# A change to a kernel

A Trainium2 kernel in Tile. Each change is traced through the code before it is run; then its result is given, and at the end why.

## The inputs

From the reference program:

~~~python
D_MODEL = 1024
BATCH = 1
SEQ = 256
DEPTH = 2
N_A_LAYERS = DEPTH // 2
N_B_LAYERS = DEPTH - N_A_LAYERS
HEAD_DIM = 64
N_HEADS_A = D_MODEL // HEAD_DIM
WIDTH_A = N_HEADS_A * HEAD_DIM
DECAY_LORA = 64
ICLR_LORA = 64
N_HEADS_B = D_MODEL // HEAD_DIM
WIDTH_B = N_HEADS_B * HEAD_DIM
MOBA_BLOCK = 256
MOBA_TOPK = 3
QUERY_CHUNK = 16
ROPE_THETA = 500000.0
ROPE_DIM = HEAD_DIM // 4
RMS_EPS = 1e-6
GN_EPS = 64e-5
NEG = -1e30
DEPTH_2 = 1
N_META = 16
EPS = 1e-6
BLOCK = 128
D_RNN = D_MODEL
RG_BLOCKS = 8
RG_BS = D_RNN // RG_BLOCKS
CONV_W = 4
RG_C = 8.0
MLA_HEADS = 16
Q_LORA = 384
KV_LORA = 256
QK_NOPE = 64
QK_ROPE = 32
V_DIM = 64
ROPE_BASE = 10000.0
PEER_HEADS = 8
PEER_NKEYS = 128
PEER_EXPERTS = PEER_NKEYS * PEER_NKEYS
PEER_QDIM = 256
PEER_TOPK = 16
IN_SIZES = (D_RNN, D_RNN, Q_LORA, KV_LORA, QK_ROPE, D_MODEL, D_MODEL)
IN_SPLITS = tuple(int(s) for s in np.cumsum(IN_SIZES)[:-1])
D_IN = int(sum(IN_SIZES))
_drawn_inputs = setup_inputs
def setup_inputs(seed=0):
    out = dict(first_inputs(seed))
    for name, value in second_inputs(seed + 1).items():
        if name != "x":
            out[name + "_2"] = value
    return out
def setup_inputs(seed=0):
    import zlib
    import numpy as np
    out = dict(_drawn_inputs(seed))
    spreads = {}
    factors = {'gn_w_a': 3.192,
     'gn_b_a': 3.029,
     'norm_kv': 5.745,
     'k_norm': 6.43,
     'norm_b': 5.958,
     'q_norm_b': 8.0,
     'norm1_g_2': 15.472,
     'rg_ba_2': 64.0,
     'rg_bx_2': 64.0,
     'q_norm_g_2': 34.015,
     'kv_norm_g_2': 41.901,
     'norm2_g_2': 121.979,
     'final_g_2': 183.979,
     'conv_b_2': 8.0}
    for name, (base, spread) in spreads.items():
        noise = np.random.default_rng([zlib.crc32(name.encode()), seed]).standard_normal(out[name].shape)
        drawn = base * np.exp(spread * noise) if base else spread * noise
        out[name] = jnp.asarray(drawn.astype(out[name].dtype))
    for name, factor in factors.items():
        out[name] = (out[name] * factor).astype(out[name].dtype)
    return out
~~~

## The kernel

This version passes the check below. Parts that the changes do not touch are left out, as marked.

~~~python
import math
from contextlib import ExitStack, nullcontext
from itertools import chain, cycle, zip_longest
import numpy as np
import concourse.bass as bass
import concourse.tile as tile
from concourse import mybir
from concourse._compat import with_exitstack
F32 = mybir.dt.float32
F32R = mybir.dt.float32r
F16 = mybir.dt.float16
U32 = mybir.dt.uint32
# ... lines 13 to 17 left out
P = 128
D = 1024
KT = D // P
T = 256
META = 16
TM = T + META
H = 16
HD = 64
CH = 64
NCH = T // CH
GW = 256
B = CH // 2
NU = 8
NB = H * NCH // 2
EXPMH = math.exp(-0.5)
TILES = ((0, P), (P, P))
TILESM = ((META, P), (META + P, P), (0, META))
DEBUG = None
# ... lines 36 to 44 stand in the diff
FB = 99
WU = 10
COLS = ["norm_a", "mu0", "mu1", "mu2", "mu3", "mu4", "mu5", "w0", "a0", "kk", "ka", "rk",
        "norm_kv", "norm_b", "norm1", "cw0", "cw1", "cw2", "cw3", "cb", "rg_ba", "rg_bx",
        "lam", "norm2"]
CIDX = {n: i for i, n in enumerate(COLS)}
def dump(tc, name, ap, dtype=F32):
    if DEBUG is None:
# ... lines 53 to 56 left out
class Ctx:
    pass
def hi_lo(nc, xh, xl, x, engine=None):
    nc.scalar.activation(xh, x, AF.Copy)
    return (engine or nc.vector).tensor_sub(xl, x, xh.bitcast(F32)).ins
def load_group(g, w, cols=GW, kt=KT, after=None):
    nc = g.nc
    wh = g.wsp.tile([P, kt, cols], F32R, tag="wh", name="wh")
    wl = g.wsp.tile([P, kt, cols], F32R, tag="wl", name="wl")
    step = min(kt, D // cols)
    for k in range(0, kt, step):
        ks = slice(k, min(kt, k + step))
        raw = g.wraw.tile([P, step, cols], F32, tag="raw", name="raw")[:, 0:ks.stop - k]
        nc.sync.dma_start(raw, w[:, ks])
# ... lines 71 to 91 stand in the diff
    return mm3(
        g.nc, out,
        lambda k: (xh[:, k, t0:t0 + nt], xl[:, k, t0:t0 + nt]),
        lambda k: (wh[:, k, :], wl[:, k, :]), kt)
def token_sums(nc, out, ones, sq, tiles, first, last):
    for j, (t0, nt) in enumerate(tiles):
        nc.tensor.matmul(out[0:nt, j:j + 1], sq[:, t0:t0 + nt], ones[:, 0:1], start=(first and j == 0), stop=last,
                         skip_group_check=True)
def rms_cols(g, pool, pst, squares, tiles, tag):
    nc = g.nc
    for i, sq in enumerate(squares):
        token_sums(nc, pst, g.ones, sq, tiles, i == 0, i == len(squares) - 1)
    m, y = (pool.tile([P, len(tiles)], F32, tag=tag + u, name=u) for u in ("ms", "rs"))
    whole = sum(nt == P for _, nt in tiles)
# ... lines 106 to 112 left out
def cols_to_rows(g, pool, ps, y, tiles, tag, bank="sm", bufs=2):
    pr = ps.tile([P, 512], F32, tag=bank, name="prow")
    for j, (t0, nt) in enumerate(tiles):
        dg = pool.tile([P, T], F32, tag=tag, name="dg", bufs=bufs)
# ... lines 117 to 120 left out
    V = nc.vector
    nc.scalar.activation(y, m, AF.Abs_reciprocal_sqrt)
    for _ in range(2):
# ... lines 124 to 126 left out
def residual_proj(g, ps, w_dram, zh, zl, xt, off=0, tag="mm"):
    def bank():
        return ps.tile([P, 512], F32, tag=tag, name="por")
# ... lines 130 to 144 left out
        xv = xt[:, 2 * q + f:2 * q + f + n, :]
        g.nc.vector.tensor_add(xv, xv, pv[:, f:f + n])
    g.next.tiles(2 * q)
def z_transposed(g, ps, z, zh, zl, q, tt, tag="sm", scale=1.0):
# ... lines 149 to 156 left out
def layer_a(g, a, xt, pxi, following):
    tc, nc = g.tc, g.nc
    V, S, G, PE = nc.vector, nc.scalar, nc.gpsimd, nc.tensor
    with ExitStack() as ctx:
        px = ctx.enter_context(tc.tile_pool(name="a_x", bufs=1))
# ... lines 162 to 183 left out
        r.psi = ctx.enter_context(tc.tile_pool(name="a_psi", bufs=1, space=PSUM, reuse_waits="tile"))
        r.pp = ctx.enter_context(tc.tile_pool(name="a_pp", bufs=1, space=PSUM, reuse_waits="tile"))
        ps = ctx.enter_context(tc.tile_pool(name="a_mm", bufs=2, space=PSUM, reuse_waits="tile"))
        pk = ctx.enter_context(tc.tile_pool(name="a_k", bufs=1, side="right", reuse_waits="tile"))
        r.pe = c_e.enter_context(tc.tile_pool(name="a_e", bufs=1, side="right"))
        turn = cycle(range(4))
# ... lines 190 to 194 left out
        pf = c_f.enter_context(tc.tile_pool(name="a_front", bufs=1, reuse_waits="tile"))
        hp = pf.tile([P, KT, T + 1], F32, tag="hp", name="hp")
        V.memset(hp[:, :, 0:1], 0.0)
        xx = pf.tile([P, KT, T], F32, tag="xx", name="xx")
        warm = ps.tile([P, 512], F32, tag="mm", name="warm")
        def warm_up(n, by):
            for _ in range(n):
                PE.matmul(warm[:, 0:P], g.ones, by, start=True, stop=True)
        warm_up(12, g.ones)
        for k in range(0, KT, 2):
            S.activation(xx[:, k:k + 2, :], xt[:, k:k + 2, :], AF.Square)
            if 0 < k < KT - 2:
                V.tensor_add(xx[:, k:k + 2, :], xx[:, k:k + 2, :], xx[:, k - 2:k, :])
        V.tensor_add(xx[:, KT - 4, :], xx[:, KT - 4, :], xx[:, KT - 3, :])
# ... lines 209 to 216 stand in the diff
        rb = cols_to_rows(g, pf, ps, rs, TILES, "xi", "mm", 4)[:, 0:T]
        warm_up(WU, xx[:, KT - 1, 0:P])
        seen = set()
        def normed(k):
            if k not in seen:
# ... lines 222 to 250 stand in the diff
            S.activation(dst[:, 2 * q:2 * q + 2, :], p.rearrange("p (f t) -> p f t", f=2), AF.Copy)
        def first_two(dst, x):
# ... lines 253 to 275 stand in the diff
                                    lambda k: [t[:, k, :] for t in x])
            S.activation(r.kr[:, 1, 2 * q:2 * q + 2, :], p.rearrange("p (f t) -> p f t", f=2), AF.Copy)
        def tok(name, q, x, put):
            w = load_group(g, a[name][q])
            p = ps.tile([P, 512], F32, tag="mm", name="pt")
            for tt in range(2):
                yield from in_parts(p[:, tt * GW:(tt + 1) * GW], lambda k: [t[:, k, tt * P:(tt + 1) * P] for t in x],
                                    lambda k: [t[:, k, :] for t in w])
            put(q, p)
        def value(q, p):
            S.activation(r.gt[:, q].rearrange("p t c -> p (t c)"), p, AF.Copy)
        def spread(q):
            for par in range(2):
                r0 = par * 64
                S.activation(r.vu[r0:r0 + 64, 4 * q:4 * q + 4, par::2, :].rearrange("p h c d -> p c h d"),
                             r.gt[r0:r0 + 64, q].rearrange("p t (h d) -> p t h d", h=4), AF.Copy)
        def gate(q, p):
            pv = p.rearrange("p (t c) -> p t c", t=2)
# ... lines 294 to 316 stand in the diff
        def place(q):
            return pxi.tile([P, 4, NCH, 2, CH], F32, tag=("xih", "xil")[q % 2], name="am")
        ams = [place(0), place(1)]
        def scores(q):
            gr[q] = Ctx()
            gr[q].am = ams.pop(0) if ams else place(q)
            yield from products(g, r, q, kb[q], gr[q].am, nb)
        def keys(q):
            kb[q] = yield from prep(g, r, q)
        def main():
            yield from keys(0)
            for q in range(4):
                for _ in zip_longest(scores(q), keys(q + 1) if q < 3 else ()):
                    yield
        kb = {}
        run([query(0, x)])
        def values():
            for q in range(4):
# ... lines 335 to 346 stand in the diff
        pv = ctx.enter_context(tc.tile_pool(name="a_v", bufs=1, side="right", reuse_waits="tile"))
        r.vu = pv.tile([P, H, NCH, HD], F32, name="vu")
        r.rr = pv.tile([P, NB, 2, B], F32, name="rr")
# ... lines 350 to 356 stand in the diff
        for q in range(4):
            spread(q)
        c_f.close()
        po = ctx.enter_context(tc.tile_pool(name="a_o", bufs=1, reuse_waits="tile"))
        r.p3 = ctx.enter_context(tc.tile_pool(name="a_3", bufs=2, reuse_waits="tile"))
# ... lines 362 to 364 left out
        def steps(q0, c, n):
# ... lines 366 to 376 left out
        def gated():
            for q in range(4):
                yield from tok("wa_g", q, xg, gate)
                with tc.issue_after(r.pow) if r.pow else nullcontext():
# ... lines 381 to 387 stand in the diff
        def outs(q0, tt):
            if not zs:
                zs.append(1)
                r.zh = pxi.tile([P, KT, T], F32R, tag="xih", name="zh")
                r.zl = pxi.tile([P, KT, T], F32R, tag="xil", name="zl")
            with tc.issue_after(r.gated), tc.issue_after(r.chain):
# ... lines 394 to 400 left out
        def out_proj(q, k0):
            g.lo = (V, V) if k0 else (G, V)
            wh, wl = load_group(g, a["wa_o"][q][:, k0:k0 + 4], kt=4)
            if q not in pw:
                pw[q] = r.pp.tile([P, 512], F32, tag=f"p{q}", name="po") if q < 2 else \
                    ps.tile([P, 512], F32, tag="mm", name="po")
            for f in range(2):
                n = 0
                for k in range(4):
                    hi, lo = (t[:, k, f * P:(f + 1) * P] for t in (wh, wl))
# ... lines 411 to 427 left out
        g.lo = G, V
# ... lines 429 to 436 left out
        g.next = following()
# ... lines 438 to 440 left out
        g.lo = V, V
def key_norms(g, r, ps, pool):
    nc = g.nc
    V, S, PE = nc.vector, nc.scalar, nc.tensor
    pn = ps.tile([P, 512], F32, tag="mm", name="pn")
    for k in range(KT):
        sq = pool.tile([P, T], F32, tag=("sg", "aa")[k % 2], name="ksq")
# ... lines 448 to 452 left out
def prep(g, r, q):
    nc, pe = g.nc, r.pe
    V, S, G, PE = nc.vector, nc.scalar, nc.gpsimd, nc.tensor
# ... lines 456 to 462 left out
    sg, aa = et("sg"), et("aa")
# ... lines 464 to 470 left out
        S.activation(dst, dst, AF.Identity, scale=0.5, bias=r.half)
    yield
    sc, sp, spp = et("sc"), et("sp"), et("spp")
# ... lines 474 to 483 left out
    S.activation(gs, gs, AF.Exp, scale=-EXPMH)
    G.tensor_mul(r.gm[:, 2 * q:2 * q + 2], gs[:, :, :, None].to_broadcast([P, 2, NCH - 1, 2]),
                 g.sel2[:, None, None, :].to_broadcast([P, 2, NCH - 1, 2]))
    S.activation(e2, sp, AF.Exp, scale=EXPMH)
    S.activation(e0, spp, AF.Exp, scale=-EXPMH)
    S.activation(e1, sp, AF.Exp, scale=-EXPMH)
# ... lines 490 to 513 left out
    for tt in range(2):
# ... lines 515 to 520 left out
def run(steps, turns=True):
    for _ in zip_longest(*steps) if turns else chain(*steps):
# ... lines 523 to 525 left out
    V, S, PE = nc.vector, nc.scalar, nc.tensor
    for h in range(4):
        f, hp = h // 2, (h % 2) * 64
# ... lines 529 to 549 left out
    V, S = nc.vector, nc.scalar
# ... lines 551 to 557 left out
        parts = []
        for n, cols in enumerate((slice(j + 1, cut), slice(cut, B)) if j < B - HALF else (slice(j + 1, B),)):
            w = cols.stop - cols.start
            t = pf.tile([P, 2 * T], F32, tag="xi", name="t", bufs=4)[:, 0:j * w].rearrange("p (i c) -> p i c", i=j)
            V.tensor_mul(t, nt[:, j, 0:j, None].to_broadcast([P, j, w]), x[:, j:j + 1, cols].to_broadcast([P, j, w]))
            parts.append((t, cols))
        for t, cols in parts:
# ... lines 565 to 576 left out
    S, PE = nc.scalar, nc.tensor
    am = gr[q].am
    y = r.p3.tile([P, NU, B], F32, tag="y", name="y")
    py, px = (r.psi.tile([P, 512], F32, tag=f"i{q % 2}", name="pi")[:, 0:NU * B].rearrange("p (u s) -> p u s", u=NU)
              for _ in range(2))
    at = [(64 - par * 64, h, 2 * cp + par, h * 2 + cp) for h in range(4) for cp in range(2) for par in range(2)]
# ... lines 583 to 595 left out
    nc, p3 = g.nc, r.p3
    V, S, G, PE = nc.vector, nc.scalar, nc.gpsimd, nc.tensor
# ... lines 598 to 603 left out
        return pool.tile([P, 512], F32, tag=tag, name="pl")
# ... lines 605 to 644 left out
    G = g.nc.gpsimd
# ... lines 646 to 651 left out
    for tt in range(2):
# ... lines 653 to 661 left out
    V, S, G = g.nc.vector, g.nc.scalar, g.nc.gpsimd
    def small(tag):
        return r.p3.tile([P, 8], F32, tag=tag, name=tag, bufs=4)
    yv = py.rearrange("p (h d) -> p h d", h=8)
    st, mn, vr, va, rs = (small(u) for u in ("st", "mn", "vr", "va", "rsy"))
# ... lines 667 to 677 left out
    V = g.nc.vector
# ... lines 679 to 682 left out
class Scaled:
    def __init__(self, g, pool, x, col, n, tags):
        self.g, self.x, self.col = g, x, col
        self.pair = tuple(pool.tile([P, KT, n], F32R, tag=t, name=t) for t in tags[0:2])
        self.sq = pool.tile([P, KT, n], F32, tag=tags[2], name="sq") if len(tags) > 2 else None
    def tiles(self, k0):
        g, nc = self.g, self.g.nc
        for k in range(k0, k0 + 2):
            x, (xh, xl) = self.x[:, k, :], (t[:, k, :] for t in self.pair)
            self.last = nc.scalar.activation(xh, x, AF.Copy, scale=g.col(self.col, k)).ins
            nc.vector.scalar_tensor_tensor(xl, x, g.col(self.col, k), xh.bitcast(F32), ALU.mult, ALU.subtract)
        if self.sq is not None:
            sq = self.sq[:, k0:k0 + 2, :]
            nc.scalar.activation(sq, self.x[:, k0:k0 + 2, :], AF.Square)
            if k0:
                nc.gpsimd.tensor_add(sq, sq, self.sq[:, k0 - 2:k0, :])
    def whole(self):
        for k in range(0, KT, 2):
            self.tiles(k)
        return self
def side_by_side(nc, outs, stat, mov, order=None):
    for ks, which in order or ((range(KT), range(len(outs))),):
        for k in ks:
            for i in which:
                out, fresh = outs[i]
                (sh, sl), (mh, ml) = stat(k, i), mov(k, i)
                for n, (m, v) in enumerate(((sh, mh), (sh, ml), (sl, mh))):
                    last = nc.tensor.matmul(out, m, v, start=(k == n == 0 and fresh), stop=(k == KT - 1 and n == 2),
                                            skip_group_check=True)
    return last.ins
def halves(p):
    return [(p[:, f * T:(f + 1) * T], f == 0) for f in range(2)]
def layer_b(g, a, xt, pxi, following):
    tc, nc, g.ahead = g.tc, g.nc, 0
    V, S, G, PE = nc.vector, nc.scalar, nc.gpsimd, nc.tensor
    with ExitStack() as ctx:
        ps = ctx.enter_context(tc.tile_pool(name="b_ps", bufs=2, space=PSUM, reuse_waits="tile"))
        px = ctx.enter_context(tc.tile_pool(name="b_x", bufs=1, reuse_waits="tile"))
        p2 = ctx.enter_context(tc.tile_pool(name="b_2", bufs=2, reuse_waits="tile"))
# ... lines 722 to 729 left out
        first = ps.tile([P, 512], F32, tag="mm", name="pj")
        done = side_by_side(nc, halves(first), lambda k, tt: [t[:, k, tt * P:(tt + 1) * P] for t in xkv],
                            lambda k, tt: [t[:, k, :] for t in w])
        first, after = [(first, done)], [g.next.last]
        rs = rms_cols(g, px, ps.tile([P, 512], F32, tag="sm", name="pst"), [g.next.sq[:, k, :] for k in (KT - 2, KT - 1)], TILES, "n")
        xb = Scaled(g, pxi, xt, "norm_b", T, ("xih", "xil")).whole().pair
        g.ahead = 30
        zh = pxi.tile([P, KT, T], F32R, tag="xih", name="zh")
        zl = pxi.tile([P, KT, T], F32R, tag="xil", name="zl")
# ... lines 739 to 742 left out
            p = ps.tile([P, 512], F32, tag="mm", name="pj")
# ... lines 744 to 751 left out
            sq = p2.tile([P, 2, GW], F32, tag="sq", name="sq")
            S.activation(sq, t, AF.Square)
            ss = p2.tile([P, 8], F32, tag="ss", name="ss")
# ... lines 755 to 771 left out
            pt = ps.tile([P, 512], F32, tag="sm", name="pt")
# ... lines 773 to 807 left out
                pS = ps.tile([P, 512], F32, tag="sc", name="pS")
# ... lines 809 to 823 left out
                pp = ps.tile([P, 512], F32, tag="sm", name="pp")
# ... lines 825 to 845 left out
        for _ in projections(0, group):
# ... lines 847 to 851 left out
        g.next = following()
# ... lines 853 to 855 left out
    V, G = nc.vector, nc.gpsimd
# ... lines 857 to 862 left out
    nc.scalar.activation(z, ab, AF.Exp, scale=-1.0)
# ... lines 864 to 877 left out
def layer_c(g, a, ht):
    tc, nc, g.ahead = g.tc, g.nc, 20
    V, S, G, PE = nc.vector, nc.scalar, nc.gpsimd, nc.tensor
    with ExitStack() as ctx:
        ps = ctx.enter_context(tc.tile_pool(name="c_ps", bufs=2, space=PSUM, reuse_waits="tile"))
        px = ctx.enter_context(tc.tile_pool(name="c_x", bufs=1, reuse_waits="tile"))
        p4 = ctx.enter_context(tc.tile_pool(name="c_4", bufs=4, reuse_waits="tile"))
        def pair():
            hi = p4.tile([P, KT, T], F32R, tag="pair", name="hi")
            lo = p4.tile([P, KT, T], F32R, tag="pair", name="lo")
            return hi, lo
# ... lines 889 to 892 left out
        first = load_group(g, a["wc_x"][0])
        xg = g.next.pair
# ... lines 895 to 904 left out
        mixed = px.tile([P, KT, T], F32, name="mixed")
# ... lines 906 to 916 left out
        with ExitStack() as c2:
            pr = c2.enter_context(tc.tile_pool(name="c_1", bufs=1, reuse_waits="tile"))
# ... lines 919 to 968 left out
            sq = pr.tile([P, KT, TM], F32, name="sq")
# ... lines 970 to 1034 left out
            pk = bank("mm")
# ... lines 1036 to 1042 left out
            for q in range(4):
                feature_gate("wc_g", q, gat)
                if q % 2:
                    last = decays(q // 2)
            halves = [slice(0, 4), slice(4, 8)]
            with tc.issue_after(last):
                for hs in halves:
                    last = S.activation(sq[:, hs], sq[:, hs], AF.Sqrt, bias=tiny).ins
# ... lines 1051 to 1054 left out
            with tc.issue_after(last):
                for hs in halves:
                    last = S.activation(gat[:, hs], gat[:, hs], AF.Gelu_apprx_tanh).ins
# ... lines 1058 to 1062 left out
        p2 = ctx.enter_context(tc.tile_pool(name="c_2", bufs=2, reuse_waits="tile"))
        zz = pair()
        def out_proj(name, q, x):
            w = load_group(g, a[name][q])
            p = bank("mm")
            for f in range(2):
                proj_feat(g, p[:, f * T:(f + 1) * T], w, x, f, T)
            return p
        for q in range(4):
            mla_heads(g, a, q, ps, p2, cqn, ckn, lrs, kvr, kro, tabq, maskn, zz)
            feature_gate("wc_ga", q, gat)
            gq = gat[:, 2 * q:2 * q + 2, :]
# ... lines 1075 to 1080 stand in the diff
            mq, gq = mixed[:, qs, :], gat[:, qs, :]
            V.scalar_tensor_tensor(gq, gq, 1.0, two(out_proj("wc_ao", q, zz)), ALU.add, ALU.mult)
            V.tensor_add(mq, mq, gq)
            S.activation(mx[0][:, qs, :], mq, AF.Copy, scale=0.5)
            V.scalar_tensor_tensor(mx[1][:, qs, :], mq, 0.5, mx[0][:, qs, :].bitcast(F32), ALU.mult, ALU.subtract)
        g.next = Ctx()
        g.next.tiles = lambda _: None
        residual_proj(g, ps, a["wc_o"], mx[0], mx[1], ht, META)
def mla_heads(g, a, q, ps, p2, cqn, ckn, lrs, kvr, kro, tabq, maskn, zz):
    tc, nc = g.tc, g.nc
    V, S, G, PE = nc.vector, nc.scalar, nc.gpsimd, nc.tensor
    QD = 96
    sc = -float(QD) ** -0.5
    def bank(tag, **kw):
        return ps.tile([P, 512], F32, tag=tag, name="m_" + tag, **kw)
    wu = load_group(g, a["wc_uq"][q], cols=4 * QD, kt=3)
    qt = p2.tile([P, 2, 4, QD], F32, tag="qt", name="qt")
    for tt in range(2):
# ... lines 1099 to 1120 left out
    for tt in range(2):
# ... lines 1122 to 1124 left out
    for tt in range(2):
# ... lines 1126 to 1144 left out
    for h in range(4):
        pS = bank("sc")
        sm = s4[:, h]
        mx = p2.tile([P, 2], F32, tag="mx", name="mx")
        for tt, (o, w, _) in enumerate(spans):
            PE.matmul(pS[:, o:o + w], qT[:, h, tt * P:(tt + 1) * P], kT[:, h, 0:w], start=True, stop=True)
        for tt, (o, w, m) in enumerate(spans):
            V.tensor_tensor_reduce(out=sm[:, o:o + w], in0=pS[:, o:o + w], in1=maskn[:, m:m + w],
                                   scale=sc, scalar=3e38, op0=ALU.add, op1=ALU.min, accum_out=mx[:, tt:tt + 1])
        for tt, (o, w, _) in enumerate(spans):
            S.activation(sm[:, o:o + w], sm[:, o:o + w], AF.Exp, scale=-1.0, bias=mx[:, tt:tt + 1],
                         accum_out=sums[:, tt, h:h + 1])
# ... lines 1157 to 1161 left out
        for tt in range(2):
# ... lines 1163 to 1169 left out
    for tt in range(2):
# ... lines 1171 to 1173 left out
    for tt in range(2):
# ... lines 1175 to 1177 left out
    z = p2.tile([P, 2, GW], F32, tag="z", name="z")
    V.tensor_mul(z.rearrange("p t (h d) -> p (t h) d", h=4), po.rearrange("p (u d) -> p u d", u=8),
                 ri[:, :, None].to_broadcast([P, 8, HD]))
    for tt in range(2):
        z_transposed(g, ps, z[:, tt, :], zz[0], zz[1], q, tt)
NK = 128
PH = 8
# ... lines 1185 to 1190 stand in the diff
    xt = ht[:, :, META:]
    with ExitStack() as ctx:
        px = ctx.enter_context(tc.tile_pool(name="d_x", bufs=1, reuse_waits="tile"))
        pk = ctx.enter_context(tc.tile_pool(name="d_k", bufs=2, reuse_waits="tile"))
# ... lines 1195 to 1206 stand in the diff
        dots = px.tile([P, 2, PH, TOPK], F32, name="dots")
        acc = [pv.tile([P, D], F32, name=f"acc{tt}") for tt in range(2)]
        def residual(tt):
            for k in range(KT):
# ... lines 1211 to 1248 stand in the diff
            V.max_index(idx[:, 0:8], vals[:, 0:8], src)
            rest = pk.tile([P, n], F32, tag=tag, name="rest")
            V.match_replace(out=rest, in_to_replace=vals[:, 0:8], in_values=src, imm_value=-3e38)
            V.max(out=vals[:, 8:16], in_=rest)
            V.max_index(idx[:, 8:16], vals[:, 8:16], rest)
        def select(tt, h, to):
            tv = pk.tile([P, 2, TOPK], F32, tag="tv", name="tv")
            iv = pk.tile([P, 2, TOPK], U32, tag="iv", name="iv")
# ... lines 1257 to 1263 stand in the diff
                V.tensor_add(cand[:, o:o + (r1 - r0) * n].rearrange("p (a b) -> p a b", b=n),
                             tv[:, 0, r0:r1, None].to_broadcast([P, r1 - r0, n]),
                             tv[:, 1, None, 0:n].to_broadcast([P, r1 - r0, n]))
            top16(ts, se, cand, "rc")
            yield
            ivf = pk.tile([P, 2, TOPK], F16, tag="ivf", name="ivf")
            V.tensor_copy(ivf, iv)
            su = pk.tile([P, 4, TOPK], U32, tag="su", name="su")
            for j, (n, op) in enumerate(((4, ALU.logical_shift_right), (2, ALU.logical_shift_right),
                                         (15, ALU.bitwise_and), (12, ALU.bitwise_and))):
                V.tensor_scalar(su[:, j], se, n, None, op)
            sf = pk.tile([P, 4, TOPK], F16, tag="sf", name="sf")
            V.tensor_copy(sf, su)
            V.scalar_tensor_tensor(sf[:, 0], sf[:, 1], -12.0, sf[:, 0], ALU.add, ALU.max)
            V.scalar_tensor_tensor(sf[:, 3], sf[:, 0], 4.0, sf[:, 3], ALU.is_ge, ALU.mult)
            V.tensor_sub(sf[:, 1], sf[:, 2], sf[:, 3])
            eq = pk.tile([P, 2, TOPK, TOPK], F16, tag="eq", name="eq")
            V.tensor_tensor(eq, rank, sf[:, 0:2, :, None].to_broadcast([P, 2, TOPK, TOPK]), ALU.is_equal)
            V.tensor_mul(eq, eq, ivf[:, :, None, :].to_broadcast([P, 2, TOPK, TOPK]))
            ix = pk.tile([P, 2, TOPK], F32, tag="ix", name="ix")
            V.tensor_reduce(ix, eq, AX.X, ALU.add)
# ... lines 1285 to 1293 stand in the diff
        def gather(b, s):
            r = ring.tile([P, 2 * D], F32, tag="uv", name="uv")
            G.indirect_dma_start(r, None, a["uv"], bass.IndirectOffsetOnAxis(ap=b.idx[:, s:s + 1], axis=0))
            return r
# ... lines 1298 to 1363 stand in the diff
    g.wraw = g.wpools.enter_context(tc.tile_pool(name="wraw", bufs=3, side="right"))
    g.wsp = g.wpools.enter_context(tc.tile_pool(name="wsp", bufs=2, side="right"))
    g.ident = cp.tile([P, P], F32, name="ident")
    nc.sync.dma_start(g.ident, a["ident"])
    g.cols = cp.tile([P, len(COLS) * KT], F32, name="cols")
    nc.sync.dma_start(g.cols, a["cols"])
# ... lines 1370 to 1373 left out
    g.col = lambda n, k: g.cols[:, CIDX[n] * KT + k:CIDX[n] * KT + k + 1]
# ... lines 1375 to 1396 left out
def constants():
# ... lines 1398 to 1407 left out
    parts = dict(ident32=ident32, sel2=sel2, sel=sel.reshape(P, KT * H), maskA=mask_a, scanm=scanm)
# ... lines 1409 to 1414 left out
def pack_w(w, cols=GW):
# ... lines 1416 to 1419 left out
def pack(i):
# ... lines 1421 to 1428 left out
    vec = dict(norm_a=i["norm_a"][0], w0=i["w0_a"][0], a0=i["a0_a"][0], kk=i["kk_a"][0], ka=i["ka_a"][0],
               rk=i["rk_a"][0].reshape(D), norm_kv=i["norm_kv"], norm_b=i["norm_b"][0], norm1=i["norm1_g_2"][0],
               cb=i["conv_b_2"][0], rg_ba=i["rg_ba_2"][0], rg_bx=i["rg_bx_2"][0], lam=i["rg_lambda_2"][0],
               norm2=i["norm2_g_2"][0])
# ... lines 1433 to 1446 left out
    wq, wg = np.split(i["w_in_b"][0], 2, axis=1)
# ... lines 1448 to 1475 left out
def hybrid_kernel(ctx, tc, a):
    px = ctx.enter_context(tc.tile_pool(name="resid", bufs=1))
    ht = px.tile([P, KT, TM], F32, name="ht")
    for k in range(0, KT, 2):
        tc.nc.sync.dma_start(ht[:, k:k + 2, META:], a["xT"][:, k:k + 2])
# ... lines 1481 to 1493 stand in the diff
    from concourse.bass_utils import run_bass_kernel_spmd as _run
    nc = _bacc.Bacc("TRN2", target_bir_lowering=False, num_devices=1)
    arrays, args = {}, {}
    for name, arr in pack(inputs).items():
        arrays[f"in_{name}"] = arr
        args[name] = nc.dram_tensor(f"in_{name}", arr.shape, mybir.dt.from_np(arr.dtype), kind="ExternalInput").ap()
    args["out"] = nc.dram_tensor("out_0_dram", (P, 2, D), F32, kind="ExternalOutput").ap()
# ... lines 1501 to 1505 left out
~~~

## The check

Each version is built for the chip and then run in the instruction-level simulator with its race detector on. The run must end, and the outputs must be finite and agree with the reference within bounds. A version can fail by a data race, a semaphore race, a deadlock, NaN or inf, wrong values, a read of memory that it has not written, or a refusal by the build. The simulator fills memory that was never written with NaN and refuses most reads of bytes that still belong to an earlier tile. Tile gives a tile its slot at its first write; tiles of one tag take their slots in the order in which the code first writes them, while other ready work may be reordered; a deadlock over slots is found when the kernel is built.

## Change 1, to the kernel above

~~~diff
--- before.py
+++ after.py
@@ -36,9 +36,6 @@
 LAG = 3
 YB = 2
 LO = 1
-I0 = 0
-I1 = 0
-I2 = 1
 NF = 2
 HALF = 5
 FA = 6
@@ -71,21 +68,21 @@
         with g.tc.high_priority(offset=g.ahead), g.tc.issue_after(after) if after else nullcontext():
             hi_lo(nc, wh[:, ks], wl[:, ks], raw, g.lo[k // step % 2])
     return wh, wl
+def load_plain(g, w, cols=GW, kt=KT):
+    t = g.wsp.tile([P, kt, cols], F32, tag=next(g.turn), name="wp")
+    for k in range(0, kt, 4):
+        g.nc.sync.dma_start(t[:, k:k + 4], w[:, k:k + 4])
+    return (t,)
+def terms(s, m):
+    return [(s[0], m[0])] if len(s) == 1 else [(s[0], m[0]), (s[0], m[1]), (s[1], m[0])]
 def mm3(nc, out, stat, mov, kt):
-    n = 0
     for k in range(kt):
-        sh, sl = stat(k)
-        mh, ml = mov(k)
-        for s, m in ((sh, mh), (sh, ml), (sl, mh)):
-            last = nc.tensor.matmul(out, s, m, start=(n == 0), stop=(n == 3 * kt - 1))
-            n += 1
+        ops = terms(stat(k), mov(k))
+        for n, (s, m) in enumerate(ops):
+            last = nc.tensor.matmul(out, s, m, start=(k == n == 0), stop=(k == kt - 1 and n == len(ops) - 1))
     return last.ins
 def proj_feat(g, out, w, x, f, n, kt=KT, width=P):
-    wh, wl = w
-    xh, xl = x
-    mm3(g.nc, out,
-        lambda k: (wh[:, k, f * P:f * P + width], wl[:, k, f * P:f * P + width]),
-        lambda k: (xh[:, k, 0:n], xl[:, k, 0:n]), kt)
+    mm3(g.nc, out, lambda k: [t[:, k, f * P:f * P + width] for t in w], lambda k: [t[:, k, 0:n] for t in x], kt)
 def proj_tok(g, out, w, x, t0, nt, kt=KT):
     wh, wl = w
     xh, xl = x
@@ -209,8 +206,7 @@
         rs = rms_cols(g, pf, ps.tile([P, 512], F32, tag="mm", name="pst"),
                       [xx[:, k, :] for k in (KT - 2, KT - 1, KT - 4)], TILES, "n")
         warm_up(8, xx[:, KT - 1, 0:P])
-        g.lo = V, G
-        first = [load_group(g, a["wa_k"][0])]
+        first = [load_plain(g, a["wa_k"][u]) for u in range(2)]
         nc.sync.dma_start(cst, a["cst"])
         nc.sync.dma_start(g.selT, a["selT"])
         nc.sync.dma_start(r.lora, a["lora_a"])
@@ -222,29 +218,27 @@
                 seen.add(k)
                 V.scalar_tensor_tensor(hp[:, k, 1:T + 1], xt[:, k, :], g.col("norm_a", k), rb, ALU.mult, ALU.mult)
                 G.tensor_sub(xx[:, k, :], hp[:, k, 0:T], hp[:, k, 1:T + 1])
-        def mixed(i, steps, E=V):
-            for k, n in steps:
-                xi = pf.tile([P, 2, T], F32, tag="xi", name="xi", bufs=4)[:, 0:n]
-                if E is G:
-                    mu = g.cols[:, CIDX[f"mu{i}"] * KT + k:CIDX[f"mu{i}"] * KT + k + n, None].to_broadcast([P, n, T])
-                    G.tensor_mul(xi, xx[:, k:k + n], mu)
-                    G.tensor_add(xi, xi, hp[:, k:k + n, 1:T + 1])
-                else:
-                    for j in range(k, min(k + 2 * n, KT)):
-                        normed(j)
-                    for j in range(n):
-                        V.scalar_tensor_tensor(xi[:, j, :], xx[:, k + j, :], g.col(f"mu{i}", k + j),
-                                               hp[:, k + j, 1:T + 1], ALU.mult, ALU.add)
-                yield k, n, xi
-        def pair(parts, E=V, pool=pxi, tags=("xih", "xil")):
-            xh, xl = (pool.tile([P, KT, T], F32R, tag=t, name=t) for t in tags)
-            for k, n, xi in parts:
-                hi_lo(nc, xh[:, k:k + n], xl[:, k:k + n], xi, E)
-                yield xh, xl
-        def mix(i, E=V):
-            return list(pair(mixed(i, ((k, 2) for k in range(0, KT, 2)), E), E))[-1]
+        def mix(i, tag):
+            x = pxi.tile([P, KT, T], F32, tag=tag, name="xm")
+            for k in range(KT):
+                for j in range(k, min(k + 2, KT)):
+                    normed(j)
+                V.scalar_tensor_tensor(x[:, k, :], xx[:, k, :], g.col(f"mu{i}", k), hp[:, k, 1:T + 1], ALU.mult, ALU.add)
+            return (x,)
+        def mixed(i):
+            for k in range(0, KT, 2):
+                xi = pf.tile([P, 2, T], F32, tag="xi", name="xi", bufs=4)
+                for j in range(2):
+                    V.scalar_tensor_tensor(xi[:, j, :], xx[:, k + j, :], g.col(f"mu{i}", k + j), hp[:, k + j, 1:T + 1],
+                                           ALU.mult, ALU.add)
+                yield k, xi
+        def pair(parts, pool, tags):
+            x = tuple(pool.tile([P, KT, T], F32R, tag=t, name=t) for t in tags)
+            for k, xi in parts:
+                hi_lo(nc, x[0][:, k:k + 2], x[1][:, k:k + 2], xi)
+            return x
         def feat(name, q, dst, x, w=None):
-            w = w or load_group(g, a[name][q])
+            w = w or load_plain(g, a[name][q])
             p = ps.tile([P, 512], F32, tag="mm", name="pf")
             for f in range(2):
                 proj_feat(g, p[:, f * T:(f + 1) * T], w, x, f, T)
@@ -253,23 +247,20 @@
             p = [ps.tile([P, 512], F32, tag="mm", name="pf") for _ in range(2)]
             for k, u, f in sorted(((k, u, f) for k in range(KT) for u, f in ((0, 0), (0, 1), (1, 0))),
                                   key=lambda t: (t[0] + LAG * t[1], t)):
-                wh, wl = (t[:, k, f * P:(f + 1) * P] for t in first[u])
-                xh, xl = (t[:, k, :] for t in x)
-                for n, (m, v) in enumerate(((wh, xh), (wh, xl), (wl, xh))):
-                    PE.matmul(p[u][:, f * T:(f + 1) * T], m, v, start=(k == n == f == 0),
-                              stop=(k == KT - 1 and n == 2), skip_group_check=True)
+                PE.matmul(p[u][:, f * T:(f + 1) * T], first[u][0][:, k, f * P:(f + 1) * P], x[0][:, k, :],
+                          start=(k == f == 0), stop=(k == KT - 1), skip_group_check=True)
             proj_feat(g, p[1][:, T:2 * T], first[1], x, 1, T)
             for u in range(2):
                 S.activation(dst[:, 2 * u:2 * u + 2, :], p[u].rearrange("p (f t) -> p f t", f=2), AF.Copy)
         def in_parts(out, stat, mov):
             for k in range(KT):
-                (sh, sl), (mh, ml) = stat(k), mov(k)
-                for n, (m, v) in enumerate(((sh, mh), (sh, ml), (sl, mh))):
-                    PE.matmul(out, m, v, start=(k == n == 0), stop=(k == KT - 1 and n == 2))
+                ops = terms(stat(k), mov(k))
+                for n, (s, m) in enumerate(ops):
+                    PE.matmul(out, s, m, start=(k == n == 0), stop=(k == KT - 1 and n == len(ops) - 1))
                 if k % 2:
                     yield
         def query(q, x):
-            w = load_group(g, a["wa_r"][q])
+            w = load_plain(g, a["wa_r"][q])
             p = ps.tile([P, 512], F32, tag="mm", name="pf")
             for f in range(2):
                 yield from in_parts(p[:, f * T:(f + 1) * T], lambda k: [t[:, k, f * P:(f + 1) * P] for t in w],
@@ -294,23 +285,18 @@
             gv = r.gt[:, q]
             S.activation(gv, pv, AF.Tanh, scale=0.5)
             r.gated = V.scalar_tensor_tensor(gv, gv, 1.0, pv, ALU.add, ALU.mult).ins
-        for i, x in enumerate(pair(mixed(2, ((0, 1), (1, 1), (2, 2), (4, 2), (6, 2))))):
-            if i == 1:
-                g.lo = V, V
-                first.append(load_group(g, a["wa_k"][1]))
-                g.lo = G, V
+        x = mix(2, "xih")
         first_two(r.kr[:, 0], x)
         for q in (2, 3):
             feat("wa_k", q, r.kr[:, 0], x)
-        wh, wl = load_group(g, a["wa_s"], cols=P)
-        for i, (j, fn) in enumerate(((1, AF.Tanh), (4, AF.Copy))):
-            x = mix(j)
+        w = load_plain(g, a["wa_s"], cols=P)
+        for i, (j, fn, tag) in enumerate(((1, AF.Tanh, "xil"), (4, AF.Copy, "xih"))):
+            x = mix(j, tag)
             pl = ps.tile([P, 512], F32, tag="mm", name="pl")
-            mm3(nc, pl[0:64, 0:T], lambda k: (wh[:, k, i * 64:i * 64 + 64], wl[:, k, i * 64:i * 64 + 64]),
-                lambda k: (x[0][:, k, :], x[1][:, k, :]), KT)
+            mm3(nc, pl[0:64, 0:T], lambda k: (w[0][:, k, i * 64:i * 64 + 64],), lambda k: (x[0][:, k, :],), KT)
             S.activation(r.lx[i * 64:i * 64 + 64, :], pl[0:64, 0:T], fn)
         key_norms(g, r, ps, r.pe)
-        x = mix(0)
+        x = mix(0, "xil")
         gr = {}
         r.kbt = pk.tile([P, 4, 2, NCH, P], F32, name="kbt")
         nb = pk.tile([P, NB, B], F32, tag="nb", name="nb")
@@ -335,12 +321,11 @@
                 yield from tok("wa_v", q, xv, value)
         fill = chain(*(query(q, x) for q in (1, 2, 3)), values())
         for i, _ in enumerate(main()):
-            if i == I1:
-                xg = mix(5, V)
-            if i == I0:
-                parts = list(mixed(3, ((k, 2) for k in range(0, KT, 2)), V))
-            if i == I2:
-                xv = list(pair(parts, V, pf, ("xx", "hp")))[-1]
+            if i == 0:
+                xg = pair(mixed(5), pxi, ("xih", "xil"))
+                parts = list(mixed(3))
+                xv = pair(parts, pf, ("xx", "hp"))
+                g.lo = V, G
             for _ in range(2 if i < FA else 1 if i < FB else 0):
                 next(fill, None)
         c_e.close()
@@ -350,7 +335,6 @@
         for par in range(2):
             o = 64 - par * 64
             G.memset(r.vu[o:o + 64, :, par::2, :], 0.0)
-            g.lo = {0: (V, V), 1: (G, G), 2: (V, G), 3: (G, V)}[LO]
             G.memset(r.rr[o + B:o + 2 * B, :, 0, :], 0.0)
         inverses(g, r, pv, pk, pf, nb)
         run([fill])
@@ -381,7 +365,7 @@
                     gates(g, r, q, pv, po, a["gn_b"])
         r.pow = None
         fill = gated()
-        g.lo = {0: (V, V), 1: (G, G), 2: (V, G), 3: (G, V)}[LO]
+        g.lo = V, V
         def y_bank(q0, tt):
             ys[q0, tt] = r.pp.tile([P, 512], F32, tag=f"p{2 + tt}", name="py")
         yc = {}
@@ -1075,6 +1059,7 @@
             S.activation(gq, gq, AF.Tanh, scale=0.5)
             mq = mixed[:, 2 * q:2 * q + 2, :]
             V.scalar_tensor_tensor(mq, mq, 1.0, two(out_proj("wc_ro", q, hg)), ALU.add, ALU.mult)
+        g.wq = [query_weight(g, a, h) for h in range(3)]
         mx = pair()
         for q in range(4):
             qs = slice(2 * q, 2 * q + 2)
@@ -1185,6 +1170,18 @@
 TOPK = 16
 RING = 9
 AHEAD = 7
+def query_weight(g, a, h):
+    if h < 3:
+        t = g.pxg.tile([P, KT, TM], F32, tag=("xsq", "xgh", "xgl")[h], name="wq")[:, :, 0:GW]
+        parts = [(slice(k, k + 4), t[:, k:k + 4]) for k in (0, 4)]
+    elif h < 7:
+        t = g.wsp.tile([P, KT, GW], F32, tag=("wh", "wl")[h % 2], name="wq")
+        parts = [(slice(k, k + 4), t[:, k:k + 4]) for k in (0, 4)]
+    else:
+        parts = [(slice(k, k + 4), g.wraw.tile([P, 4, GW], F32, tag="raw", name="wq")) for k in (0, 4)]
+    for ks, t in parts:
+        g.nc.sync.dma_start(t, a["wd_q"][h][:, ks])
+    return [t for _, t in parts]
 def layer_d(g, a, ht, wpools):
     tc, nc, g.ahead = g.tc, g.nc, 0
     V, S, G, PE = nc.vector, nc.scalar, nc.gpsimd, nc.tensor
@@ -1195,12 +1192,16 @@
         ring = ctx.enter_context(tc.tile_pool(name="d_ring", bufs=RING, reuse_waits="tile"))
         ps = ctx.enter_context(tc.tile_pool(name="d_ps", bufs=2, space=PSUM, reuse_waits="tile"))
         pv = ctx.enter_context(tc.tile_pool(name="d_pv", bufs=1, space=PSUM, reuse_waits="tile"))
+        kys = px.tile([P, 2, NK], F32, name="kys")
+        nc.sync.dma_start(kys, a["keysT"])
+        g.wq += [query_weight(g, a, h) for h in range(3, 5)]
         iota = px.tile([P, TOPK], F32, name="iota")
         nc.sync.dma_start(iota, a["iota"])
         gain = {}
         for n in ("norm2_b", "final_b"):
             gain[n] = px.tile([P, D], F32, name=n)
             nc.sync.dma_start(gain[n], a[n])
+        g.wq += [query_weight(g, a, h) for h in range(5, PH)]
         rank = px.tile([P, 2, TOPK, TOPK], F16, name="rank")
         G.tensor_copy(rank, iota[:, None, None, :].to_broadcast([P, 2, TOPK, TOPK]))
         xtok = [px.tile([P, D], F32, name=f"xtok{tt}") for tt in range(2)]
@@ -1211,38 +1212,46 @@
                 PE.matmul(acc[tt][:, k * P:(k + 1) * P], xt[:, k, tt * P:(tt + 1) * P], g.ident, start=(k % 4 == 0),
                           stop=False, skip_group_check=True)
         pf = ctx.enter_context(tc.tile_pool(name="d_f", bufs=1, reuse_waits="tile"))
-        sc = pf.tile([P, 2, PH, 2, NK], F32, name="sc")
-        xg = Scaled(g, pf, xt, "norm2", T, ("xgh", "xgl", "xsq")).whole()
-        xg, sq = xg.pair, xg.sq
-        kys = pf.tile([P, 2, NK], F32, name="kys")
-        nc.sync.dma_start(kys, a["keysT"])
-        def queries(h):
-            w = load_group(g, a["wd_q"][h])
-            p = ps.tile([P, 512], F32, tag="mm", name="pq")
-            side_by_side(nc, halves(p), lambda k, f: [t[:, k, f * P:(f + 1) * P] for t in w],
-                         lambda k, f: [t[:, k, :] for t in xg])
-            return p
-        ahead = [queries(0)]
+        later = pf.tile([P, PH, 2, NK], F32, name="sc1")
+        sc = {}
+        xg = pf.tile([P, KT, T], F32, name="xg")
+        sq = ring.tile([P, 2 * D], F32, tag="uv", name="sq").rearrange("p (k t) -> p k t", k=KT)
+        for k in range(0, KT, 2):
+            for j in range(k, k + 2):
+                V.tensor_scalar(xg[:, j, :], xt[:, j, :], g.col("norm2", j), None, ALU.mult)
+            S.activation(sq[:, k:k + 2, :], xt[:, k:k + 2, :], AF.Square)
+            if k:
+                G.tensor_add(sq[:, k:k + 2, :], sq[:, k:k + 2, :], sq[:, k - 2:k, :])
+        def queries(h, to, tiles=slice(0, T)):
+            w, n = g.wq[h], tiles.stop - tiles.start
+            to.append(ps.tile([P, 512], F32, tag="mm", name="pq"))
+            p = to[-1]
+            for k in range(KT):
+                for f in range(2):
+                    PE.matmul(p[:, f * n:(f + 1) * n], w[k // 4][:, k % 4, f * P:(f + 1) * P], xg[:, k, tiles],
+                              start=(k == f == 0), stop=(k == KT - 1), skip_group_check=True)
+                yield
+        ahead = []
+        for _ in queries(0, ahead, slice(0, P)):
+            pass
         rs = rms_cols(g, px, ps.tile([P, 512], F32, tag="sm", name="pst"), [sq[:, k, :] for k in (KT - 2, KT - 1)], TILES, "d")
-        residual(0)
-        def scores(h):
-            q = pf.tile([P, 2, T], F32, tag="q", name="q", bufs=2)
-            S.activation(q, ahead.pop(0).rearrange("p (f t) -> p f t", f=2), AF.Copy)
-            if h < PH - 1:
-                ahead.append(queries(h + 1))
+        def scores(h, tiles=(0, 1)):
+            n = P * len(tiles)
+            q = pf.tile([P, 2, T], F32, tag="q", name="q", bufs=2)[:, :, 0:n]
+            S.activation(q, ahead.pop(0)[:, 0:2 * n].rearrange("p (f t) -> p f t", f=2), AF.Copy)
             p = ps.tile([P, 512], F32, tag="sm", name="psc")
-            for tt in range(2):
+            for j in range(len(tiles)):
                 for f in range(2):
-                    o = (tt * 2 + f) * NK
-                    PE.matmul(p[:, o:o + NK], q[:, f, tt * P:(tt + 1) * P], kys[:, f, :], start=True, stop=True)
-            for tt in range(2):
-                S.activation(sc[:, tt, h].rearrange("p f n -> p (f n)"), p[:, tt * 2 * NK:(tt + 1) * 2 * NK], AF.Copy,
-                             scale=rs[:, tt:tt + 1])
+                    o = (j * 2 + f) * NK
+                    done = PE.matmul(p[:, o:o + NK], q[:, f, j * P:(j + 1) * P], kys[:, f, :], start=True, stop=True)
+            for j, tt in enumerate(tiles):
+                sc[tt, h] = later[:, h] if tt else pf.tile([P, 2, NK], F32, tag="sc0", name="sc0", bufs=3)
+                S.activation(sc[tt, h].rearrange("p f n -> p (f n)"), p[:, j * 2 * NK:(j + 1) * 2 * NK], AF.Copy)
+            return done.ins
         def token_rows(tt):
             for j in range(2):
                 js = slice(j * 512, (j + 1) * 512)
-                V.scalar_tensor_tensor(xtok[tt][:, js], acc[tt][:, js], rs[:, tt:tt + 1], gain["norm2_b"][:, js],
-                                       ALU.mult, ALU.mult)
+                V.tensor_mul(xtok[tt][:, js], acc[tt][:, js], gain["norm2_b"][:, js])
         def top16(vals, idx, src, tag):
             n = src.shape[-1]
             V.max(out=vals[:, 0:8], in_=src)
@@ -1257,7 +1266,7 @@
             ts = pk.tile([P, TOPK], F32, tag="ts", name="ts")
             se = pk.tile([P, TOPK], U32, tag="se", name="se")
             for f in range(2):
-                top16(tv[:, f], iv[:, f], sc[:, tt, h, f, :], "rs")
+                top16(tv[:, f], iv[:, f], sc[tt, h][:, f, :], "rs")
                 yield
             cand = pk.tile([P, 112], F32, tag="cand", name="cand")
             for r0, r1, n, o in ((0, 4, TOPK, 0), (4, TOPK, 4, 64)):
@@ -1285,9 +1294,9 @@
             to.idx = pk.tile([P, TOPK], U32, tag="idx", name="idx")
             V.scalar_tensor_tensor(to.idx, ix[:, 0], float(NK), ix[:, 1], ALU.mult, ALU.add)
             nm, sm = (pk.tile([P, 1], F32, tag=u, name=u) for u in ("nm", "esm"))
-            V.tensor_scalar(nm, ts[:, 0:1], -1.0, None, ALU.mult)
+            V.tensor_scalar(nm, ts[:, 0:1], rs[:, tt:tt + 1], -1.0, ALU.mult, ALU.mult)
             to.e = pk.tile([P, TOPK], F32, tag="ex", name="ex", bufs=3)
-            S.activation(to.e, ts, AF.Exp, bias=nm, accum_out=sm)
+            S.activation(to.e, ts, AF.Exp, scale=rs[:, tt:tt + 1], bias=nm, accum_out=sm)
             V.reciprocal(sm, sm)
             S.activation(to.e, to.e, AF.Copy, scale=sm)
             yield
@@ -1298,66 +1307,88 @@
         def expert(b, s, r):
             junk = pk.tile([P, D], F32, tag="junk", name="junk", bufs=1)
             d = dots[:, b.tt, b.h, s:s + 1]
-            V.tensor_tensor_reduce(out=junk, in0=r[:, 0:D], in1=xtok[b.tt], scale=1.0, scalar=0.0, op0=ALU.mult,
-                                   op1=ALU.add, accum_out=d)
+            done = V.tensor_tensor_reduce(out=junk, in0=r[:, 0:D], in1=xtok[b.tt], scale=1.0, scalar=0.0,
+                                          op0=ALU.mult, op1=ALU.add, accum_out=d)
             gl, cf = (pk.tile([P, 1], F32, tag=u, name=u, bufs=4) for u in ("gl", "cf"))
-            S.activation(gl, d, AF.Gelu_apprx_tanh)
+            S.activation(gl, d, AF.Gelu_apprx_tanh, scale=rs[:, b.tt:b.tt + 1])
             S.activation(cf, gl, AF.Copy, scale=b.e[:, s:s + 1])
             dg = pk.tile([P, P], F32, tag="dg", name="dg", bufs=3)
             S.activation(dg, g.ident, AF.Copy, scale=cf)
             for j in range(2):
-                PE.matmul(acc[b.tt][:, j * 512:(j + 1) * 512], dg, r[:, D + j * 512:D + (j + 1) * 512], start=False,
-                          stop=(b.h == PH - 1 and s == TOPK - 1), skip_group_check=True)
-        def close(tt):
-            ss, m, y = (px.tile([P, 1], F32, name=f"{u}{tt}") for u in ("fss", "fm", "fy"))
-            o = pk.tile([P, D], F32, tag="out", name="o", bufs=1)
-            S.activation(o, acc[tt], AF.Square, accum_out=ss)
-            V.tensor_scalar(m, ss, 1.0 / D, 1e-6, ALU.mult, ALU.add)
+                summed = PE.matmul(acc[b.tt][:, j * 512:(j + 1) * 512], dg, r[:, D + j * 512:D + (j + 1) * 512],
+                                   start=False, stop=(b.h == PH - 1 and s == TOPK - 1), skip_group_check=True)
+            return done.ins, summed.ins
+        def squares(tt):
+            ss, m = px.tile([P, 2], F32, name=f"fss{tt}"), px.tile([P, 1], F32, name=f"fm{tt}")
+            junk = pk.tile([P, D], F32, tag="junk", name="junk", bufs=1)
+            for j in range(2):
+                js = slice(j * 512, (j + 1) * 512)
+                S.activation(junk[:, js], acc[tt][:, js], AF.Square, scale=D ** -0.5, accum_out=ss[:, j:j + 1])
+            V.tensor_scalar(m, ss[:, 0:1], ss[:, 1:2], 1e-6, ALU.add, ALU.add)
+            return m
+        def close(tt, m):
+            y = px.tile([P, 1], F32, name=f"fy{tt}")
             G.tensor_tensor(y, m, g.mhalf[:, 0:1], ALU.pow)
+            o = ring.tile([P, 2 * D], F32, tag="uv", name="o")[:, 0:D]
             for j in range(2):
                 js = slice(j * 512, (j + 1) * 512)
                 V.scalar_tensor_tensor(o[:, js], acc[tt][:, js], y, gain["final_b"][:, js], ALU.mult, ALU.mult)
                 nc.sync.dma_start(a["out"][:, tt, js], o[:, js])
         order = [(tt, h) for tt in range(2) for h in range(PH)]
-        scores(0)
-        token_rows(0)
-        todo, waiting = [], []
-        for i, (tt, h) in enumerate(order):
-            b = Ctx()
-            b.tt, b.h = tt, h
-            if i == 0:
-                for _ in select(tt, h, b):
-                    pass
-                nxt = None
-            else:
-                for _ in nxt[1]:
-                    pass
-                b = nxt[0]
-            if i + 1 < len(order):
-                n = Ctx()
-                n.tt, n.h = order[i + 1]
-                if i + 1 < PH:
-                    scores(i + 1)
-                nxt = n, select(n.tt, n.h, n)
-                if i == 2:
-                    residual(1)
-                    token_rows(1)
+        units = [Ctx() for _ in order]
+        for b, (b.tt, b.h) in zip(units, order):
+            b.steps = select(b.tt, b.h, b)
+        waiting, last = [], None
+        def behind(i):
+            return tc.issue_after(last[i]) if last else nullcontext()
+        done = scores(0, (0,))
+        for _ in units[0].steps:
+            pass
+        with tc.issue_after(done):
+            residual(0)
+            token_rows(0)
+            for _ in queries(1, ahead):
+                pass
+            scores(1)
+            for _ in queries(0, ahead, slice(P, T)):
+                pass
+            scores(0, (1,))
+        for i, b in enumerate(units):
+            then = units[i + 1] if i + 1 < len(units) else None
+            asked = queries(i + 2, ahead) if i + 2 < PH else iter(())
+            for _ in b.steps:
+                pass
+            if i == 1:
+                residual(1)
+                token_rows(1)
             for s in range(TOPK):
                 waiting.append((b, s, gather(b, s)))
-                if s % 4 == 1 and nxt:
-                    next(nxt[1], None)
+                if s % 3 == 0 and then:
+                    with behind(0):
+                        next(then.steps, None)
+                if s % 2:
+                    with behind(1):
+                        next(asked, None)
                 if len(waiting) > AHEAD:
-                    expert(*waiting.pop(0))
-            if i == PH:
-                close(0)
+                    last = expert(*waiting.pop(0))
+            if i + 2 < PH:
+                for _ in asked:
+                    pass
+                with behind(1):
+                    scores(i + 2)
+            if i == PH + 2:
+                m0 = squares(0)
+            if i == PH + 4:
+                close(0, m0)
         for w in waiting:
             expert(*w)
-        close(1)
+        close(1, squares(1))
         wpools.close()
 def setup(ctx, tc, a):
     g = Ctx()
     g.tc, g.nc, g.ahead = tc, tc.nc, 0
     g.lo = (tc.nc.vector, tc.nc.vector)
+    g.turn = cycle(("wh", "wl"))
     nc = g.nc
     cp = ctx.enter_context(tc.tile_pool(name="const", bufs=1))
     g.wpools = ExitStack()
@@ -1481,13 +1512,12 @@
     g = setup(ctx, tc, a)
     tc.nc.sync.dma_start(ht[:, :, 0:META], a["metaT"])
     xt = ht[:, :, META:]
-    with ExitStack() as c1:
-        with ExitStack() as c2:
-            pxi = c2.enter_context(tc.tile_pool(name="pairs", bufs=3, reuse_waits="tile"))
-            layer_a(g, a, xt, pxi, lambda: Scaled(g, pxi, xt, "norm_kv", T, ("xih", "xil", "xih")))
-            pxg = c1.enter_context(tc.tile_pool(name="c_xg", bufs=1, side="right", reuse_waits="tile"))
-            layer_b(g, a, xt, pxi, lambda: Scaled(g, pxg, ht, "norm1", TM, ("xgh", "xgl", "xsq")))
-        layer_c(g, a, ht)
+    with ExitStack() as c2:
+        pxi = c2.enter_context(tc.tile_pool(name="pairs", bufs=3, reuse_waits="tile"))
+        layer_a(g, a, xt, pxi, lambda: Scaled(g, pxi, xt, "norm_kv", T, ("xih", "xil", "xih")))
+        g.pxg = g.wpools.enter_context(tc.tile_pool(name="c_xg", bufs=1, side="right", reuse_waits="tile"))
+        layer_b(g, a, xt, pxi, lambda: Scaled(g, g.pxg, ht, "norm1", TM, ("xgh", "xgl", "xsq")))
+    layer_c(g, a, ht)
     layer_d(g, a, ht, g.wpools)
 def kernel(**inputs):
     import concourse.bacc as _bacc
~~~

### Trace

1. The diff, in order.
   - `I0`, `I1` and `I2` go.
   - `load_plain` is added (one F32 tile from `wsp`, tag from `g.turn`), with `terms`; `mm3` and `proj_feat` take one or two operands.
   - Layer a: `first`, `mix`, `mixed`, `pair`, `feat`, `first_two` and `in_parts` change. Tags are `xih`, `xil`, `xi`, `xx`, `hp`, `wh`, `wl`; `g.lo` moves.
   - Layer c: three `query_weight` tiles go into `g.pxg`.
   - Layer d: plain queries, unscaled scores, `sc0`/`later`, `rs` moved into Exp and Gelu, and a new loop with `issue_after`; `squares` and `close` change, and `sq` and `o` come from the ring.
   - `setup` gains `g.turn`; `pxg` moves into `g.wpools`.

2. Operand arity. Does any matmul pair a one-element tuple with a pair? `feat`, `query`, `first_two` and the lora products take `load_plain` and `mix`, both one-element F32. `tok` takes `load_group` with `xg` and `xv` from `pair`, both two-element. Layers b and c keep pairs, so `terms` gives three products there. No mixture of F32 and F32R occurs in the printed calls.

3. Flags in `first_two`. For `u=0`, `k=0,f=0` has start and clears its 2 KiB bank's bits; `k=0,f=1` has no start, meets clear bits and overwrites. For `u=1`, the sorted order covers only f=0. `proj_feat` for f=1 then starts again and clears bits, not data, after f=0 has finished (the Trainium skill's PSUM page: `first_mm` clears bits only). Both halves hold.

4. Who writes `xx` and `hp` before `mixed`, which no longer calls `normed`? `x = mix(2, "xih")` walks k=0..7 and normalises `k` and `k+1` ahead of use, so all eight columns exist before `mixed(5)` and `mixed(3)` at `i == 0`. `xv` takes slots `xx` and `hp` (bufs=1). `parts = list(mixed(3))` fills four `xi` tiles, equal to its bufs=4, before `pair` writes, and `mix(0)` came earlier. The earlier reads are therefore traced ahead of the overwrite.

5. `pxi` slots, three per tag, 8 KiB each.
   - `xih`: mix2, mix4, xg, place0, place2, zh. mix2 and mix4 end early, so place2 finds a slot.
   - `xil`: mix1, mix0, xg, place1, place3, zl. mix0 lives until query 3.
   - place3 is the fourth live candidate if mix1 has gone: mix0, place1, xg, then place3, which waits for mix0. Does that wait close a circle? mix0's readers are the queries, which need only plain weights and a `mm` bank; nothing there needs place3. The wait is finite.

6. `wsp` slots. Plain loads alternate: wa_k0 `wh`, wa_k1 `wl`, wa_k2 `wh`, wa_k3 `wl`, wa_s `wh`, then queries 0 to 3 on `wl`, `wh`, `wl`, `wh`. Each tag has two slots, and each tile is finished by its own matmuls before a later tile needs the slot. `fill` runs queries and values one after another, and with two slots per tag the pair loads for `wa_v` meet at most one live plain tile in each tag.

7. `g.wq` in layer c. Can the DMA into `xsq`, `xgh`, `xgl` overwrite live activations? The three tiles are requested after the loop that runs `feature_gate("wc_ga", ...)`; the last loop, as printed, uses `zz`, `gat` and `mixed`. The tags have one slot each, so first writes wait on earlier readers. Weights of those readers were queued earlier on sync, so no circle forms. h=3..6 take `wl`, `wh`, `wl`, `wh`, two each; h=7 takes two of three `raw` slots. All eight heads have a home.

8. Space in layer d. Before: `sc` 16384, three xg tiles 24576, `kys` 1024, `q` 4096, `out` 4096, together 50176. After: `later` 8192, `xg` 8192, `sc0` 3072, `q` 4096, `kys` 1024, `pxg` 3×8704=26112, together 50688. Growth is 512 bytes. The printed rest: ring 73728, `wsp` 32768, `raw` 12288, `ht` 8704, about 18500 in `px` and 12500 in `pk`, `ident` and `cols` 1280. The sum is near 210.5 thousand against about 208 KiB on the SBUF page. The remaining constants are left out, so the total cannot be closed; the growth is small and remains a risk.

9. Scaling by `rs`. `xg` holds x·gain without `rs`, so scores lack a positive per-token factor, and top-16 order within a token is unchanged. `nm` is −ts0·rs and Exp has scale `rs`, giving exp(rs·(ts−ts0)). `xtok` lacks `rs`, and Gelu's scale supplies it. The algebra agrees.

10. The first trips of layer d.
    - `queries(0)` on 128 tokens writes columns 0..255; `scores(0,(0,))` reads `[:, 0:256]`.
    - `queries(1)` is appended and popped, then `queries(0, slice(P,T))` and `scores(0,(1,))`, with j=0 and tt=1 writing `later[:,0]`. `ahead` never mixes heads.
    - In trip i, `asked` makes eight yields over s=1,3,..,15 and is drained before `scores(i+2)`. `sc0` for i+2 reuses slot (i−1)%3, whose reader has ended. Trip 5 asks head 7; trip 6 asks none.
    - At i=8 the reads are `later[:,0]`, written at the start.

11. Ring and edges. `waiting` holds at most 8, the ring 9; `o` at i=12 makes 7+1. `sq` is freed after `token_sums`. `idx` (bufs 2) and `ex` (bufs 3) cover units i−1, i, i+1. Does `behind` build a cycle? Each edge points to an expert traced earlier, whose inputs are still earlier; all edges follow trace order.

12. Final norm. `squares(0)` comes at i=10, after unit 7's last experts issued in trip 8. Square with scale D^-0.5 over two halves gives the mean; adding 1e-6 matches `EPS`. PSUM: `mm` 2, `sm` 2, two `acc` of two banks, eight in all.

13. Weighing. No printed line produces a race, a circle, an unwritten read or a wrong factor. The riskiest new access is the DMA of query weights into `xgh`, `xgl`, `xsq` while layer c finishes; its placement after the last `wc_ga` gate and the one-slot tags close it. The 512-byte growth leaves a build refusal possible but not shown. The forecast is a pass.

Verdict before the run: it passes the check (chance of passing: 77 in 100).

### Result

The version passed the check. It also gave the right result on a Trainium2 chip.

## Why change 1 passed

A near version deadlocked:

~~~text
DeadlockException: Deadlock detected!
Tile xx_450 (needed by I-452, InstActivation from kernel.py::57) is waiting for a slot of tag 'xx' (without tag= or offset=, a tile's tag is its name) of pool 'a_front' (bufs=1); all of that tag's slots are held by xx_123.
Tile xi_430 (needed by I-431, InstTensorScalarPtr from kernel.py::232) is waiting for a slot of tag 'xi' (without tag= or offset=, a tile's tag is its name) of pool 'a_front' (bufs=4); all of that tag's slots are held by xi_416, xi_419, xi_422, xi_425.
Tile pp_575 (needed by I-579, InstMatmult from kernel.py::477) is waiting for a slot of tag 'p0' of pool 'a_pp' (bufs=1); all of that tag's slots are held by pp_531.
[cut]
~~~

From that version to this one:

~~~diff
--- before.py
+++ after.py
@@ -323,6 +323,6 @@
         for i, _ in enumerate(main()):
             if i == 0:
+                xg = pair(mixed(5), pxi, ("xih", "xil"))
                 parts = list(mixed(3))
-                xg = pair(mixed(5), pxi, ("xih", "xil"))
                 xv = pair(parts, pf, ("xx", "hp"))
                 g.lo = V, G
~~~

The riskiest place is the `xi` tag in `a_front`, with `bufs=4`. `parts = list(mixed(3))` runs four trips and keeps all four `xi` tiles until `xv = pair(parts, pf, ("xx", "hp"))` reads them. In this version `xg = pair(mixed(5), pxi, ("xih", "xil"))` stands ahead of it. There `pair` consumes `mixed(5)` tile by tile and `hi_lo` reads each, so those slots come free. `mixed(5)` has also finished reading the old `xx` and `hp` before `xv` asks for their single slots.

The near version only swaps the two lines. Its message then shows the circle. `xi_430`, needed by I-431 (`kernel.py::232`, by the diff's line counts the `scalar_tensor_tensor` in `mixed`, and here `mixed(5)`, since `mixed(3)` makes only four tiles), waits while `xi_416`, `xi_419`, `xi_422` and `xi_425`, the four tiles of `parts`, hold all four slots. `xx_450`, needed by I-452 (`kernel.py::57`, the copy in `hi_lo`, here for `xv`), waits for `xx_123`. That tile cannot be released until `mixed(5)` has read it, and `parts` cannot be released until `xv` is written. The `pp_575` line is likely a consequence; the message is cut. The deciding rule is the checker's slot rule, stated with the check and shown by the message.

The trace in hindsight. The forecast was right. Step 4 came nearest: it counted "four `xi` tiles, equal to its bufs=4" and named `xx` and `hp` as single slots. It closed on reads being "traced ahead of the overwrite" and did not ask whether `mixed(5)` must precede `parts`, which is what decides. The gap is an omission. Recounted: two steps slip, without touching the verdict. Step 10 puts the reads of `later[:,0]` at i=8, but `next(then.steps, None)` already runs all of unit 8's selection in trip 7. Step 11 lets `idx` cover three units, but its two slots hold only units i and i+1; that is enough, because `gather` reads the indices of unit i−1 in trip i−1. Step 8's 50176, 50688 and 512 bytes recompute. Its full total left some constants out and used estimates for `px` and `pk`; the pass settles that the build fits. The pass also settles step 5's question about place3 and step 11's about `behind`.

To carry over. When a change keeps a list of tiles that fills all slots of a tag, check that any other user of that tag whose reads must end before the list's reader can take its output slots is consumed first.
